# A change to a kernel

A Trainium2 kernel in Tile. Each change is traced through the code before it is run; then its result is given, and at the end why.

## The inputs

From the reference program:

~~~python
D_MODEL = 1024
BATCH = 1
SEQ = 512
DEPTH = 1
DEC_BATCH = 8
DEC_SEQ = 8
PAST_LEN = 1024
PAGE_SIZE = 128
N_DA_HEADS = 4
DA_DK = 64
DA_DV = 128
DA_WIDTH = N_DA_HEADS * DA_DV
QK_WIDTH = N_DA_HEADS * 2 * DA_DK
N_SG_GROUPS = 4
SG_CH = (D_MODEL - DA_WIDTH) // N_SG_GROUPS
SG_WIDTH = N_SG_GROUPS * SG_CH
CHUNK = 128
IN_WIDTH = 2 * QK_WIDTH + DA_WIDTH + 2 * SG_WIDTH
MIX_WIDTH = DA_WIDTH + SG_WIDTH
N_BUCKETS = 32
MAX_DISTANCE = 128
Q_BLOCK = 128
N_EXPERT_GROUPS = 4
EXPERTS_PER_GROUP = 4
N_EXPERTS = N_EXPERT_GROUPS * EXPERTS_PER_GROUP
TOP_K_IN_GROUP = 2
D_EXPERT = 512
N_MOD = 6
EPS = 1e-6
kernel_name = "hymba_diffattn_gmlp_hmoe_step"
_first_inputs = setup_inputs
_narrow_inputs = setup_inputs
~~~

The reference program's inputs, by name, type and shape:

~~~text
x_prompt: float32 [1, 512, 1024]
x_sample: float32 [8, 8, 1024]
c_prompt: float32 [1, 1024]
c_sample: float32 [8, 1024]
cache_k: float32 [80, 1, 128, 4, 128]
cache_v: float32 [80, 1, 128, 4, 128]
page_table: int32 [8, 8]
w_ada: float32 [1, 1024, 6144]
b_ada: float32 [1, 6144]
w_in: float32 [1, 1024, 2560]
w_o: float32 [1, 1024, 1024]
lam_q1: float32 [1, 64]
lam_k1: float32 [1, 64]
lam_q2: float32 [1, 64]
lam_k2: float32 [1, 64]
g_subln: float32 [1, 128]
rel_bias: float32 [32, 4]
g_sg_ln: float32 [1, 4, 128]
b_sg_ln: float32 [1, 4, 128]
w_s: float32 [1, 4, 128, 128]
b_s: float32 [1, 4, 128]
w_rg: float32 [1, 1024, 4]
b_rg: float32 [1, 4]
w_re: float32 [1, 1024, 16]
b_re: float32 [1, 16]
w_gate: float32 [1, 16, 1024, 512]
w_up: float32 [1, 16, 1024, 512]
w_down: float32 [1, 16, 512, 1024]
g_final: float32 [1024]
~~~

## The kernel

This version passes the check below. Parts that the changes do not touch are left out, as marked.

~~~python
import math
from contextlib import ExitStack
import numpy as np
import concourse.bass as bass
import concourse.tile as tile
from concourse import mybir
from concourse._compat import with_exitstack
F32 = mybir.dt.float32
F32R = mybir.dt.float32r
I32 = mybir.dt.int32
AF = mybir.ActivationFunctionType
ALU = mybir.AluOpType
AX = mybir.AxisListType
PSUM = bass.MemoryType.PSUM
DRAM = bass.MemoryType.DRAM
# ... lines 16 to 21 left out
W0P = 776
NBIG = 4
NMID = 6
NSMALL = NMID + 3
# ... lines 26 to 38 stand in the diff
    n = np.maximum(n, 0)
    nf = np.maximum(n, 1).astype(np.float32)
    large = MAX_EXACT + (np.log(nf / np.float32(MAX_EXACT)) / np.float32(np.log(128 / MAX_EXACT))
                         * np.float32(32 - MAX_EXACT)).astype(np.int32)
    large = np.minimum(large, 31)
    return np.where(n < MAX_EXACT, n, large)
class _Cols:
    def __init__(self):
        self.parts = []
        self.at = {}
        self.n = 0
    def add(self, name, a):
        a = np.asarray(a, np.float32)
        full = np.zeros((128, a.shape[1]), np.float32)
        full[:a.shape[0]] = a
        self.at[name] = (self.n, self.n + a.shape[1], a.shape[0])
        self.parts.append(full)
        self.n += a.shape[1]
def _constants():
# ... lines 58 to 73 left out
    c.add("pair", np.concatenate([row + 1, row + NTOK + 1], 1))
# ... lines 75 to 77 left out
    c.add("iota_e", np.tile(np.arange(16), (128, 1)))
# ... lines 79 to 102 left out
@with_exitstack
def step_kernel(ctx, tc, a, dbg=None):
    nc = tc.nc
    (x_prompt, x_sample, c_prompt, c_sample, cache_k, cache_v, page_table, w_ada, b_ada, w_in, w_o,
# ... lines 107 to 114 stand in the diff
    banks = ctx.enter_context(ExitStack())
    con = pool("con")
    dram = pool("dram", space=DRAM)
    def ring(p, n, tag):
# ... lines 119 to 128 left out
    vslot = ring(pool("rv", 3, first), 2048, "v")
# ... lines 130 to 141 left out
    def rows_of(row, n, parts=128):
        return bass.AP(tensor=row.tensor, offset=row.offset, ap=[[0, parts], [1, n]])
    blob = con.tile([128, _CONST.shape[1]], F32, name="blob")
    startt = vslot("startt")
    def C(name):
# ... lines 147 to 169 stand in the diff
        while live:
            ready = [done.get(s[1], math.inf) if not isinstance(s[1], float) else s[1] for s in live]
            n = next((n for n, t in enumerate(ready) if t <= clock), None)
            if n is None:
                clock = min(ready)
                assert clock < math.inf, [s[1] for s in live]
                continue
            try:
                wait = next(live[n][0])
                live[n][1] = clock + wait if isinstance(wait, (int, float)) else wait
# ... lines 180 to 192 left out
    for g in range(4):
        row = b_ada[0:1, g // 2 * 1024 + g % 2 * 128:]
        A.dma_start(bias0[32 * g:32 * g + 32],
                    bass.AP(tensor=row.tensor, offset=row.offset, ap=[[0, 32], [256, 4], [1, 128]]))
    ident, ones = C("ident"), C("ones")
    mhalf = con.tile([128, 8], F32, name="mhalf")
    G.memset(mhalf, -0.5)
    def rsqrt(src, parts, n, scale):
# ... lines 201 to 203 left out
        G.tensor_tensor(r[:parts, :n], t[:parts, :n], mhalf[:parts, :n], op=ALU.pow)
        return r[:parts, :n]
    def split(raw, h, l):
        A.copy(h, raw)
        return V.tensor_tensor(l, raw, h, op=ALU.subtract)
# ... lines 209 to 215 left out
    V.tensor_scalar(ce, ce, 1.0, None, op0=ALU.add)
# ... lines 217 to 219 left out
    def ada_rows(pm, n, tile_of):
        for k in range(8):
            for g in range(4):
                T.matmul(pm[32 * g:32 * g + 32, :n], cT[:, k, :], tile_of(k)[:, g * n:(g + 1) * n],
# ... lines 224 to 227 left out
    def ada_rest(j):
# ... lines 229 to 233 left out
        pm = bank("acc")
# ... lines 235 to 247 left out
        S.dma_start(m, bass.AP(tensor=row.tensor, offset=row.offset + 1024, ap=[[1024, 8], [0, 8], [1, 1024]])
                    if sample else rows_of(row, 1024))
# ... lines 250 to 254 left out
        A.activation(sq, xin[t], AF.Square, accum_out=ss)
        V.tensor_scalar(xin[t], xin[t], rsqrt(ss, 128, 1, 1.0 / D), None, op0=ALU.mult)
        for k2 in range(2):
# ... lines 258 to 276 left out
    def ada_first(q):
# ... lines 278 to 286 left out
        pm = bank("w")
        ada_rows(pm, 128, tile_of)
        ms = bias0[:, q]
        V.tensor_tensor(ms, pm[:, :128], ms, op=ALU.add)
# ... lines 291 to 297 left out
    def modulate(q):
# ... lines 299 to 307 left out
        G.tensor_tensor(h, h, scT[:, ks, 1:9, None].to_broadcast(sh4), op=ALU.mult)
        G.tensor_tensor(h, h, shT[:, ks, 1:9, None].to_broadcast(sh4), op=ALU.add)
        hv = h.rearrange("p k b q -> p k (b q)")
        A.copy(hs[:, ks, :64], hv)
        G.tensor_tensor(hs[:, ks, 64:], hv, hs[:, ks, :64], op=ALU.subtract)
    def mm3(out, x, w, first, last):
        T.matmul(out, x[0], w[0], start=first, stop=False)
        T.matmul(out, x[0], w[1], start=False, stop=False)
        T.matmul(out, x[1], w[0], start=False, stop=last)
    def mm2(out, x, w, first, last):
        T.matmul(out, x, w[0], start=first, stop=False)
# ... lines 319 to 322 left out
    G.memset(vsm[0][64:, :], 0.0)
# ... lines 324 to 326 left out
    def load_win(c, k2):
        raw = wpage("win")
        S.dma_start(raw.rearrange("p (k f) -> p k f", k=2),
                    w_in[0, k2 * 256:(k2 + 1) * 256, c * 512:(c + 1) * 512].rearrange("(k p) f -> p k f", p=128))
        return raw
    def weight_stream():
        todo = [(load_win, c, k2) for c in (4, 3) for k2 in range(4)] + [(load_wout, j) for j in range(8)]
        raw = [f(*x) for f, *x in todo[:2]]
        for n in range(len(todo)):
# ... lines 336 to 341 stand in the diff
    def z_steps(c, done, sample, load, ahead=None):
        acc = [bank("acc") for _ in range(4)]
        sb = bank("x")
        def prepare(k2):
            raw = load(c, k2)
# ... lines 347 to 349 left out
        if ahead is None:
            ws = [prepare(0)]
        for k2 in range(4):
            if ahead is not None:
                ws = ahead
                ws.append(next(load))
            elif k2:
                ws.append(prepare(k2))
            w = [[x[:, k * 512:(k + 1) * 512] for x in ws[-2 if ahead is not None else -1]] for k in range(2)]
            for k in (2 * k2, 2 * k2 + 1):
                for t in range(4):
                    cs = slice((k % 4) * 512 + t * 128, (k % 4) * 512 + (t + 1) * 128)
                    mm3(acc[t], (hh[k // 4][:, cs], hl[k // 4][:, cs]), w[k % 2], k == 0, k == 7)
                    if ahead is not None:
                        yield 0.0
            for k in (2 * k2, 2 * k2 + 1):
# ... lines 366 to 368 left out
        A.copy(lo[:64], sb[64:128, :])
        V.tensor_tensor(sample, sb[:64, :], lo[:64], op=ALU.add)
        for t in range(4):
            done(t, acc[t], A.copy if t % 2 else V.tensor_copy)
# ... lines 373 to 376 left out
    def z_heads(raw, h, scale, zTs):
        wh, wl = wpage("winh", F32R), wpage("winl", F32R)
        split(raw, wh, wl)
        pz, pzs = bank("acc"), bank("acc")
        for k in range(8):
            cs = slice((k % 4) * 512, (k % 4 + 1) * 512)
            wk = [x[:, k * 128:(k + 1) * 128] for x in (wh, wl)]
            T.matmul(pz, wk[0], hh[k // 4][:, cs], start=(k == 0), stop=False)
            T.matmul(pz, wk[0], hl[k // 4][:, cs], start=False, stop=False)
            T.matmul(pzs[:, :128], wk[0], hs[:, k], start=(k == 0), stop=False)
            T.matmul(pz, wk[1], hh[k // 4][:, cs], start=False, stop=(k == 7))
            T.matmul(pzs[:, :128], wk[1], hs[:, k], start=False, stop=(k == 7))
        z = half("zT")
        A.mul(z, pz, scale)
# ... lines 391 to 401 left out
    def attention_tables():
# ... lines 403 to 410 left out
        V.tensor_scalar(lam, lam, LAM_INIT, None, op0=ALU.add)
# ... lines 412 to 426 left out
        S.dma_start(hank, bass.AP(tensor=bwt.tensor, offset=bwt.offset + W0P, ap=[[1, 128], [WLEN, 4], [1, 256]]))
# ... lines 428 to 444 left out
        for j in range(2):
            pf = bank("w")
            T.matmul(pf, C("seld"), hdv[:, 4 * j:4 * j + 4, :], start=True, stop=True)
# ... lines 448 to 450 left out
        T.matmul(pf[:, :8], C("seld"), hdn, start=True, stop=True)
# ... lines 452 to 463 left out
    kvi = pd.tile([128, 8, 4], I32, name="kvi")
    def page_rows():
        pti = tiny([128, 8], "pti", I32, bufs=1)
        for i in range(8):
            pg_ = page_table[:, i:i + 1]
            S.dma_start(pti[16 * i:16 * i + 16], bass.AP(tensor=pg_.tensor, offset=pg_.offset, ap=[[0, 16], [8, 8]]))
        ptf = tiny([128, 8], "ptf", bufs=1)
        V.tensor_copy(ptf, pti)
        keep(V.scalar_tensor_tensor(kvi, ptf[:, :, None].to_broadcast([128, 8, 4]), 64.0,
                                    C("pid16")[:, None, :].to_broadcast([128, 8, 4]), op0=ALU.mult, op1=ALU.add))
    def gather(t, view, idx):
        G.indirect_dma_start(out=t, out_offset=None, in_=view,
                             in_offset=bass.IndirectOffsetOnAxis(ap=idx, axis=0))
        return t
    ck = cache_k.rearrange("n l (r h j) a d -> (n l r h) (j a d)", r=16, h=4)
    cv = cache_v.rearrange("n l (r h j) a d -> (n l r h) (j a d)", r=16, h=4)
    mxn = pd.tile([128, 8], F32, name="mxn")
    def decode_start():
# ... lines 482 to 490 left out
        V.reduce_max(mxn, snew, axis=AX.X)
# ... lines 492 to 498 left out
    def decode_all():
        kr, vr = ([[None] * 4 for _ in range(8)] for _ in range(2))
        def fetch(t, slot, view, b, ns):
# ... lines 502 to 508 stand in the diff
            for pair in range(2):
                for h in (2 * pair, 2 * pair + 1):
                    pk = bank("w")
                    for j in range(4):
                        T.transpose(pk[:, j * 128:(j + 1) * 128],
# ... lines 514 to 520 stand in the diff
                if h < 3:
                    keep(ins)
            yield 0.0
            V.tensor_tensor(P[:, hf * 512:(hf + 1) * 512], sp, biasD[:, hf * 512:(hf + 1) * 512], op=ALU.add)
            fetch(kr, kslot, ck, b + 1, (2 * hf, 2 * hf + 1))
            if hf == 0:
                fetch(vr, vslot, cv, b + 1, (0, 1))
        def softmax(b, P):
            Pn = tiny([128, 64], "Pn", bufs=2)
            mx = tiny([128, 1], "mxd")
            V.reduce_max(mx, P, axis=AX.X)
            V.tensor_scalar(mx, mx, mxn[:, b:b + 1], -1.0, op0=ALU.max, op1=ALU.mult)
            sm = tiny([128, 2], "smd")
            A.activation(P, P, AF.Exp, bias=mx, accum_out=sm[:, 0:1])
            A.activation(Pn, snew[:, b, :], AF.Exp, bias=mx, accum_out=sm[:, 1:2])
            st = tiny([128, 1], "std")
            V.tensor_tensor(st, sm[:, 0:1], sm[:, 1:2], op=ALU.add)
# ... lines 538 to 544 stand in the diff
            pa = bank("s")
            for j in range(8):
                T.matmul(pa[:, j * 32:(j + 1) * 32], P[:, j * 128:(j + 1) * 128], cb, start=True, stop=True)
            T.matmul(pa[:64, 256:288], Pn, cb, start=True, stop=True)
            aT = half("aTd")
            A.copy(aT[:, :256], pa[:, :256])
# ... lines 551 to 557 stand in the diff
                for h in range(4):
                    v = vr[b][j // 2][:, (j % 2) * 512 + h * 128:(j % 2) * 512 + (h + 1) * 128] if j < 8 else \
                        vsm[0][:, h * 128:(h + 1) * 128]
                    T.matmul(po[32 * h:32 * h + 32, :], aT[:, j * 32 + 8 * h:j * 32 + 8 * h + 32], v,
                             start=(j == 0), stop=(j == 8))
            fetch(vr, vslot, cv, b + 1, (2, 3))
            va = tiny([128, 1], "vad")
            A.activation(junk, po, AF.Square, accum_out=va)
# ... lines 566 to 572 stand in the diff
        fetch(kr, kslot, ck, 0, range(4))
        yield 0.0
        fetch(vr, vslot, cv, 0, range(4))
        before = None
        for b in range(8):
            P = page("Pd")
            yield from scores(b, 0, P)
            if before:
                yield from values(b - 1, *before)
            yield from scores(b, 1, P)
            before = softmax(b, P)
# ... lines 584 to 586 left out
        done["decoded"] = clock + 1.0
# ... lines 588 to 596 left out
    def prompt_scores(h, i, qT, kT):
        n = (i + 1) * 128
        near = min(n, 256)
        P = page("Pp").rearrange("p (m k) -> p m k", m=2)
# ... lines 601 to 604 left out
        for m in range(2):
            V.tensor_tensor(P[:, m, n - near:n], outs[m][:, n - near:n], biasP[:, h, 256 - near:], op=ALU.add)
            if n > near:
                A.activation(P[:, m, :n - near], outs[m][:, :n - near], AF.Identity, bias=far[:, h:h + 1])
        mx = tiny([128, 2], "mxp")
        V.reduce_max(mx, P[:, :, :n], axis=AX.X)
        V.tensor_scalar(mx, mx, -1.0, None, op0=ALU.mult)
        sm = tiny([128, 2], "smp")
        for m in range(2):
            A.activation(P[:, m, :n], P[:, m, :n], AF.Exp, bias=mx[:, m:m + 1], accum_out=sm[:, m:m + 1])
        V.reciprocal(sm, sm)
        V.tensor_tensor(sm[:, 1:2], sm[:, 1:2], nlam, op=ALU.mult)
        V.tensor_scalar(P[:, 0, :n], P[:, 0, :n], sm[:, 0:1], None, op0=ALU.mult)
        V.scalar_tensor_tensor(P[:, 0, :n], P[:, 1, :n], sm[:, 1:2], P[:, 0, :n], op0=ALU.mult, op1=ALU.add)
        return P
    def prompt_values(h, i, P, zv, o):
        n = (i + 1) * 128
        pa = bank("w")
        for j in range(i + 1):
            T.transpose(pa[:, j * 128:(j + 1) * 128], P[:, 0, j * 128:(j + 1) * 128], ident)
        aT = half("aTp")
        (A.copy if i % 2 else V.tensor_copy)(aT[:, :n], pa[:, :n])
# ... lines 627 to 630 left out
        A.copy(o[:, i, h * 128:(h + 1) * 128], po[:, :128])
# ... lines 632 to 651 left out
    def gate_tables():
# ... lines 653 to 670 left out
        T.matmul(pw[:64, :36], C("rep"), sgin, start=True, stop=True)
        V.tensor_copy(sgr, pw[:64, :36])
        for g in range(4):
            V.tensor_tensor(bd[:, g], sgr[:, 8 * g:8 * g + 8][:, None, :].to_broadcast([64, 8, 8]),
                            C("bm")[:, :, None].to_broadcast([64, 8, 8]), op=ALU.mult)
# ... lines 676 to 699 left out
    x1sd = dram.tile([64, 1024], F32, name="x1sd")
# ... lines 701 to 704 left out
    def router_tables():
        zero = half("zero")
        G.memset(zero, 0.0)
# ... lines 708 to 723 left out
    def mix_transposed(mg, m):
        for x in m:
            x.append(pslot("m", F32R))
        for k in range(4):
            pm = bank("acc")
# ... lines 729 to 735 stand in the diff
        return raw
    def z_cols(j, zT):
        return zT[j // 4][:, (j % 4) * 512:(j % 4 + 1) * 512]
    def residual(j, xs_, zT):
# ... lines 740 to 742 left out
        A.copy(z_cols(j, zT), px)
    def out_cols(j, w, m, zT):
        pz = bank("acc")
        for k in range(8):
            o = slice((k % 4) * 512, (k % 4 + 1) * 512)
            wk = [x[:, k * 128:(k + 1) * 128] for x in w]
            T.matmul(pz, wk[0], m[0][k // 4][:, o], start=(k == 0), stop=False)
            T.matmul(pz, wk[0], m[1][k // 4][:, o], start=False, stop=False)
            T.matmul(pz, wk[1], m[0][k // 4][:, o], start=False, stop=(k == 7))
            yield 0.0
        z = z_cols(j, zT)
        V.scalar_tensor_tensor(z, pz, modT[:, 0, j:j + 1], z, op0=ALU.mult, op1=ALU.add)
        sq = sqs[0] if j == 0 else half("sq2")
        A.activation(sq, z, AF.Square)
        if 0 < j < 7:
            V.tensor_tensor(sqs[0], sqs[0], sq, op=ALU.add)
        if j == 7:
            sqs.append(sq)
    def router_prompt():
# ... lines 762 to 764 left out
        V.reduce_sum(lg0, sh.rearrange("p k e -> p e k"), axis=AX.X)
# ... lines 766 to 768 left out
    def logits_half(k2, zT):
        pl = bank("s")
        for k in range(4):
            T.matmul(pl[32 * k:32 * k + 32, :], wk[:, 4 * k2 + k, :], zT[k2][:, k * 512:(k + 1) * 512],
                     start=True, stop=not (k2 and k % 3 == 0))
        if k2:
            for k, sq in ((0, sqs[0]), (3, sqs[1])):
                T.matmul(pl[32 * k:32 * k + 32, :], C("sumc"), sq, start=False, stop=True)
            V.tensor_tensor(lgT[0], pl, lgT[0], op=ALU.add)
        else:
            lgT.append(half("lgT"))
            V.tensor_copy(lgT[0], pl)
    def logits_prompt():
        pl = bank("x")
        for o in range(4):
            T.matmul(pl[:, 21 * o:21 * o + 21], lgT[0][:, o * 128:(o + 1) * 128], C("selg"), start=True, stop=True)
# ... lines 785 to 791 left out
    def norm_rows(o, r, x, zT, diag):
        for k2 in range(2):
            pm = bank("acc")
            for k in range(4):
                T.matmul(pm[:, k * 128:(k + 1) * 128], zT[k2][:, k * 512 + o * 128:k * 512 + (o + 1) * 128],
                         diag[:, (4 * k2 + k) * 128:(4 * k2 + k + 1) * 128], start=True, stop=True)
            A.activation(x.rearrange("t (k d) -> t d k", k=8)[:, k2 * 64:(k2 + 1) * 64, :],
                         pm.rearrange("t (d k) -> t d k", k=8), AF.Copy, scale=r[:, o:o + 1])
        G.dma_start(h2d[rows_at(o)[0], :], x, accum_op=ALU.add)
    def sum_rows(o, zT):
        for k2 in range(2):
            pm = bank("acc")
# ... lines 804 to 810 stand in the diff
        load_x(4, x)
        pm = bank("w")
        for k in range(4):
            T.transpose(pm[:, k * 64:(k + 1) * 64], mgs[:, k * 128:(k + 1) * 128], ident[:64, :64])
        A.copy(mT[:, :256], pm[:, :256])
        yield 1.0
        yield ("wo", 7)
        pz = bank("w")
        for k in range(8):
            for cc in range(2):
                T.matmul(pz[64 * cc:64 * cc + 64, :], osT[:, k, :] if k < 4 else mT[:, (k - 4) * 64:(k - 3) * 64],
                         wo[k][:, cc * 512:(cc + 1) * 512],
# ... lines 823 to 825 left out
        A.copy(hi[:64], pz[64:128, :])
        for cc, z in enumerate((pz[:64], hi[:64])):
            cs = slice(cc * 512, (cc + 1) * 512)
            tm = half("gm")
            keep(V.tensor_tensor(tm[:64], z, g1[:, cs], op=ALU.mult))
            V.tensor_tensor(x[:64, cs], x[:64, cs], tm[:64], op=ALU.add)
        rows, p = rows_at(4)
        S.dma_start(x1sd, x[:p])
# ... lines 834 to 843 left out
        for k2 in range(2):
            pm = bank("w")
            for k in range(4):
                kk = k2 * 4 + k
                T.transpose(pm[:, k * p:(k + 1) * p], hp[:p, kk * 128:(kk + 1) * 128], ident[:p, :p])
            A.copy(hT[:, k2 * 4:k2 * 4 + 4, :p], pm[:, :4 * p].rearrange("p (k t) -> p k t", k=4))
# ... lines 850 to 859 left out
    def route():
# ... lines 861 to 863 left out
        def first_max(v, rows, name):
            b4 = [128, 5, rows, 4]
            m, mm, eq = tl([rows], name + "m"), tl([rows], name + "x"), tl([rows, 4], name + "e")
            V.reduce_max(m, v, axis=AX.X)
            V.tensor_tensor(eq, v, m[:, :, :, None].to_broadcast(b4), op=ALU.is_equal)
            V.tensor_tensor(eq, eq, C("pri")[:, None, None, :].to_broadcast(b4), op=ALU.mult)
            V.reduce_max(mm, eq, axis=AX.X)
            V.tensor_tensor(eq, eq, mm[:, :, :, None].to_broadcast(b4), op=ALU.is_equal)
# ... lines 872 to 889 left out
        V.tensor_tensor(d2, d2, og, op=ALU.mult)
        V.reduce_sum(e2, d2, axis=AX.X)
        A.activation(e2, e2, AF.Exp)
        gp = tl([], "gp")
        V.reduce_sum(gp, d, axis=AX.X)
        V.reciprocal(gp, gp)
        rr = tl([], "rr")
        V.tensor_scalar(rr, e2, 1.0, None, op0=ALU.add)
# ... lines 898 to 901 left out
        V.tensor_tensor(wtl, wts, wth, op=ALU.subtract)
        yield
    s16 = [128, 16, 16]
    def st(shape, name, dt=F32):
# ... lines 906 to 912 stand in the diff
    idxt, idxd = ([con.tile([128, n], I32, name=f"{x}{i}") for i, n in enumerate(NCOL)] for x in ("idxt", "idxd"))
    rowf = [con.tile([128, 4, n], F32, name=f"rowf{i}") for i, n in enumerate(NCOL)]
    dup = con.tile([128, 4, NSMALL], F32, name="dup")
    idxs = con.tile([128, NSMALL], I32, name="idxs")
    FAR = 128.0 * NJOB
    def positions():
        pp = bank("x")[:, :96].rearrange("p (t e) -> p t e", e=16)
        T.matmul(pp, C("before"), M, start=True, stop=False)
# ... lines 921 to 923 left out
    def pair_rows(slot, ncol, ring):
        se = tiny([128, 2, 5, 16], "se", bufs=1)
        V.tensor_tensor(se, E, slot[:, None].to_broadcast([128, 2, 5, 16]), op=ALU.mult)
        slots, sjf, srf = (tiny([128, 2, 5], x, bufs=1) for x in ("slots", "sjf", "srf"))
        V.reduce_sum(slots, se, axis=AX.X)
        sj = tiny([128, 2, 5], "sj", I32, bufs=1)
        V.tensor_copy(sj, slots)
        V.tensor_scalar(sj, sj, 7, None, op0=ALU.logical_shift_right)
        V.tensor_copy(sjf, sj)
        V.scalar_tensor_tensor(srf, sjf, -128.0, slots, op0=ALU.mult, op1=ALU.add)
        n = 10 * ncol
        b4 = [128, 2, 5, ncol]
        cols = lambda x: x[:, :n].rearrange("p (j t n) -> p j t n", j=2, t=5)
        eq, op = cols(half("eq")), cols(half("op", F32R))
        V.tensor_tensor(eq, C("iota_j")[:, None, None, :ncol].to_broadcast(b4), sjf[:, :, :, None].to_broadcast(b4),
                        op=ALU.is_equal)
        V.tensor_tensor(op, eq, C("pair").rearrange("p (j t) -> p j t", j=2)[:, :, :, None].to_broadcast(b4),
                        op=ALU.mult)
        orows = []
        for t, k in ((1, 4), (0, 1)):
            orow = ring("orow", F32R).rearrange("p (j t r) -> p j t r", j=2, t=4)[:, :, :k]
            sh = [128, 2, k, 128]
            V.tensor_tensor(orow, C("iota_r")[:, None, None, :].to_broadcast(sh),
                            srf[:, :, t:t + k, None].to_broadcast(sh), op=ALU.is_equal)
            orows += [(orow[:p, j, m], j, t + m) for p in (128 if t else 64,) for m in range(k) for j in range(2)]
        pp = bank("x")
        def sums(out, values):
            for orow, j, t in orows:
                T.matmul(out, orow, values[:orow.shape[0], j, t], start=(t == 1 and j == 0), stop=(t == 0 and j == 1))
        sums(pp[:, :ncol], op)
        def weights(row):
            ow = half("ow", F32R)[:, :2 * n].rearrange("p (j t s n) -> p j t s n", j=2, t=5, s=2)
            for i, w in enumerate((wth, wtl)):
                V.tensor_tensor(ow[:, :, :, i, :], eq, w.rearrange("p t j -> p j t")[:, :, :, None].to_broadcast(b4),
                                op=ALU.mult)
            sums(pp[:, 128:128 + 2 * ncol], ow.rearrange("p j t s n -> p j t (s n)"))
            m = row.shape[1]
            V.tensor_copy(row, pp[:, 128:128 + m])
            V.tensor_tensor(row, pp[:, 128 + ncol:128 + ncol + m], row, op=ALU.add)
        return pp[:, :ncol], weights
    def write_lists(pair, i):
        n = NCOL[i]
        pair = pair[:, :n]
        pd1, pd2 = (tiny([128, 24], x, bufs=1)[:, :n] for x in ("pd1", "pd2"))
        V.tensor_scalar(pd1, pair, float(NTOK), -float(NTOK), op0=ALU.is_gt, op1=ALU.mult)
        V.scalar_tensor_tensor(pd1, pair, -1.0, pd1, op0=ALU.add, op1=ALU.add)
        V.tensor_scalar(idxt[i], pd1, 0.0, None, op0=ALU.max)
        V.tensor_scalar(pd2, pair, 0.0, C("trash"), op0=ALU.is_equal, op1=ALU.mult)
        V.tensor_tensor(rowf[i][:, 3], pd1, pd2, op=ALU.add)
        V.tensor_copy(idxd[i], rowf[i][:, 3])
        V.tensor_scalar(rowf[i][:, 1], pd1, 512.0, None, op0=ALU.is_ge)
        V.tensor_scalar(rowf[i][:, 2], pd1, 512.0, None, op0=ALU.is_lt)
    def order_experts():
        pos = positions()
        key = st([128, 16], "key")
# ... lines 979 to 984 stand in the diff
        V.tensor_scalar(big, rank, float(NBIG), 192.0, op0=ALU.is_lt, op1=ALU.mult)
        V.scalar_tensor_tensor(base, rank, float(NBIG), rank, op0=ALU.min, op1=ALU.add)
        V.tensor_tensor(cap, cap, capm, op=ALU.add)
        V.tensor_tensor(cap, cap, big, op=ALU.add)
        slot = tiny([128, 5, 16], "slot", bufs=1)
        s5 = [128, 5, 16]
# ... lines 991 to 1007 stand in the diff
            V.scalar_tensor_tensor(idxs[:, lo:hi], dup[:, 3, lo:hi], 128.0 / p, C("tile")[:, lo:hi],
                                   op0=ALU.mult, op1=ALU.add)
    def list_over():
        pos = tiny([128, 6, 16], "pos", bufs=1)
        V.tensor_copy(pos, positions())
        over = st([128, 16], "over")
        V.tensor_tensor(over, pos[:, 5, :], cap, op=ALU.subtract)
        nj, nj1 = st([128, 16], "nj"), st([128, 16], "nj1")
        V.tensor_scalar(nj, over, 0.0, None, op0=ALU.is_gt)
# ... lines 1017 to 1020 left out
        V.tensor_tensor(work16, C("iota_e")[:, None, :].to_broadcast(s16), C("iota_e")[:, :, None].to_broadcast(s16),
                        op=ALU.is_lt)
        V.tensor_tensor(work16, work16, nj[:, None, :].to_broadcast(s16), op=ALU.mult)
        ob = st([128, 16], "ob")
        V.reduce_sum(ob, work16, axis=AX.X)
        tot = st([128, 1], "tot")
        V.reduce_sum(tot, nj, axis=AX.X)
        V.tensor_copy(toti, tot)
        yield
        slot = tiny([128, 5, 16], "slot", bufs=1)
        s5 = [128, 5, 16]
        V.tensor_tensor(slot, pos[:, :5], cap[:, None, :].to_broadcast(s5), op=ALU.is_lt)
        V.scalar_tensor_tensor(slot, slot, FAR, pos[:, :5], op0=ALU.mult, op1=ALU.add)
        shift = st([128, 16], "shift")
        V.scalar_tensor_tensor(shift, ob, 128.0, cap, op0=ALU.mult, op1=ALU.subtract)
        V.tensor_tensor(slot, slot, shift[:, None, :].to_broadcast(s5), op=ALU.add)
        pair, weights = pair_rows(slot, NOVER, page)
        write_lists(pair, 1)
        yield
        weights(rowf[1][:, 0])
        yield
        oe = st([128, 16], "oe")
        V.tensor_tensor(oe, ob, nj, op=ALU.add)
        s24 = [128, NOVER, 16]
        ge, le2 = (half(x)[:, :NOVER * 16].rearrange("p (a b) -> p a b", a=NOVER) for x in ("ge", "le2"))
        ij = C("iota_j")[:, :NOVER, None].to_broadcast(s24)
# ... lines 1047 to 1049 left out
        V.tensor_tensor(ge, ge, le2, op=ALU.mult)
        V.tensor_tensor(ge, ge, C("iota_e")[:, None, :].to_broadcast(s24), op=ALU.mult)
        oeid = st([128, NOVER], "oeid")
        V.reduce_sum(oeid, ge, axis=AX.X)
        V.scalar_tensor_tensor(idxo, oeid[:, :, None].to_broadcast([128, NOVER, 2]), 256.0,
                               C("pid2")[:, None, :].to_broadcast([128, NOVER, 2]), op0=ALU.mult, op1=ALU.add)
    wgv = w_gate.rearrange("l e (p h k) f -> (l e p h) (k f)", p=128, h=2)
    wuv = w_up.rearrange("l e (p h k) f -> (l e p h) (k f)", p=128, h=2)
    wdv = w_down.rearrange("l e (p h k) f -> (l e p h) (k f)", p=128, h=2)
    raw_order = "vvvvv" + RING * 20
# ... lines 1060 to 1070 stand in the diff
        G.indirect_dma_start(out=xg[:p], out_offset=None, in_=h2d[:, :],
                             in_offset=bass.IndirectOffsetOnAxis(ap=idxt[0][:p, j:j + 1], axis=0))
        return xg
    def put(y, idx, parts=1):
        G.indirect_dma_start(out=x1d[:, :].rearrange("n (g c) -> (n g) c", g=parts), out_offset=bass.IndirectOffsetOnAxis(ap=idx, axis=0), in_=y, in_offset=None,
# ... lines 1076 to 1079 left out
            h, l = wpage("weh", F32R), wpage("wel", F32R)
            split(raw[:, q * 1024:(q + 1) * 1024], h, l)
            out.append((h, l))
        return out
# ... lines 1084 to 1092 stand in the diff
                for k in range(4):
                    kk = 4 * k2 + k
                    T.transpose(px[:, k * 128:(k + 1) * 128], xg[:, kk * 128:(kk + 1) * 128], ident)
# ... lines 1096 to 1101 stand in the diff
                yield
# ... lines 1103 to 1113 stand in the diff
            A.activation(sg, pz[0][b], AF.Silu)
            V.scalar_tensor_tensor(he.rearrange("t (k f) -> t f k", k=4), pz[1][b].rearrange("t (f k) -> t f k", k=4),
                                   rowf[0][:, 0, js[b]:js[b] + 1], sg.rearrange("t (f k) -> t f k", k=4),
                                   op0=ALU.mult, op1=ALU.mult)
# ... lines 1118 to 1123 left out
        for hf in range(2):
            yield
            w = halves(raws[r, 4 + hf])
            if hf == 0:
                py = [[bank("acc"), bank("acc")] for _ in range(n)]
            for k in range(2):
                kk = 2 * hf + k
                for b in range(n):
                    for cc in range(2):
                        mm3(py[b][cc], [es[b][:, o + kk * 128:o + (kk + 1) * 128] for o in (0, 512)],
                            [x[:, cc * 512:(cc + 1) * 512] for x in w[k]], kk == 0, kk == 3)
        ys = [page("y") for _ in range(n)]
        for b in range(n):
            g2 = g2p
            if b == 0:
                g2 = ys[b]
                A.activation(g2, g2p, AF.Identity, scale=rowf[0][:, 2, js[b]:js[b] + 1],
                             bias=rowf[0][:, 1, js[b]:js[b] + 1])
# ... lines 1142 to 1145 left out
        for b in range(n):
            put(ys[b], idxd[0][:, js[b]:js[b] + 1])
        yield
    def small_job(r, j):
# ... lines 1150 to 1152 left out
        xg = load_tokens(j, p)
        yield
        px = bank("w")
        for k in range(8):
            T.transpose(px[:, k * p:(k + 1) * p], xg[:p, k * 128:(k + 1) * 128], ident[:p, :p])
        xT = half("xT")
        A.copy(xT[:, :w], px[:, :w])
        for hf in range(2):
            yield
            if hf == 0:
                pz = bank("acc")
            for k in range(4):
                kk = 4 * hf + k
                for g in range(tiles):
                    up, c = divmod(g, tiles // 2)
                    T.matmul(pz[p * g:p * g + p, :w], xT[:, kk * p:(kk + 1) * p],
                             raws[r, 2 * up + hf][:, k * 512 + c * w:k * 512 + (c + 1) * w], start=(kk == 0), stop=(kk == 7))
        sg, he = half("sg"), half("he")
        A.activation(sg[64:128, :w], pz[0:64, :w], AF.Silu)
        V.scalar_tensor_tensor(he[:64, :w].rearrange("t (k f) -> t f k", k=4),
                               pz[64:128, :w].rearrange("t (f k) -> t f k", k=4), dup[64:128, 0, n:n + 1],
# ... lines 1174 to 1182 left out
        py = bank("acc")
# ... lines 1184 to 1189 left out
        A.activation(y, g2x[tiles], AF.Identity, scale=dup[:, 2, n:n + 1], bias=dup[:, 1, n:n + 1])
# ... lines 1191 to 1211 left out
    for _ in first_z:
# ... lines 1213 to 1224 left out
    for h in range(4):
# ... lines 1226 to 1241 left out
        if h == 2:
            ada_rest(3)
            G.memset(qbd, 0.0)
            page_rows()
            decoding = decode_all()
            next(decoding)
    router_prompt()
    first.close()
# ... lines 1250 to 1253 left out
    def bulk():
        nonlocal late, modt, diag, gf, g2p, g2s, x1s, g2x
        zvs = pslot("zvs").rearrange("p (t f) -> p t f", t=4)
        zu = pslot("zu").rearrange("p (t f) -> p t f", t=4)
        weights = weight_stream()
        ws = [next(weights)]
        yield from z_steps(4, lambda t, pz, ev: ev(zvs[:, t, :], pz), vsm[1], weights, ws)
        norms = [lambda t=t: lnorm(zvs[:, t, :], 128) for t in range(4)] + [lambda: lnorm(vsm[1], 64)]
        norms += [lambda t=t: subln(mgA[:, t, :], 128) for t in range(4)]
        for n, wait in enumerate(z_steps(3, lambda t, pz, ev: ev(zu[:, t, :], pz), mgs, weights, ws)):
            if n % 3 == 2 and norms:
                norms.pop(0)()
            yield wait
# ... lines 1267 to 1272 left out
        modt = ring(pool("mx", 5, late, side="right", reuse_waits="tile"), 1024, "m")
        sh2, diag = load_mod(modt("sh2"), "sh2", False), modt("diag")
        V.tensor_tensor(diag.rearrange("p (k f) -> p k f", k=8), ident[:, None, :].to_broadcast([128, 8, 128]),
                        modT[:, 2, :, None].to_broadcast([128, 8, 128]), op=ALU.mult)
        sqs.append(pool("sqs", 1, late, side="right").tile([128, 512], F32, name="sqs"))
        x1 = pslot("x1")
        xr.extend(load_x(o, x) for o, x in enumerate((x1[:, :1024], x1[:, 1024:], modt("x1"), modt("x1"))))
        hp = page("h2p")
        A.copy(hp.rearrange("t (k d) -> t d k", k=8), sh2.rearrange("t (d k) -> t d k", k=8))
        A.dma_start(h2d[0:512, :].rearrange("(o t) d -> t o d", o=4), hp[:, None, :].to_broadcast([128, 4, 1024]))
        yield from mix_transposed(zu, m)
        zT.extend([pslot("zT"), pslot("zT")])
        residual(0, xr, zT)
        for j in range(8):
            if j < 7:
                ws.append(next(weights))
                residual(j + 1, xr, zT)
            yield from out_cols(j, ws[8 + j], m, zT)
            if j == SPJ:
                logits_half(0, zT)
                yield 0.0
        e = [pslot("end") for _ in range(3)]
        gf, g2p, g2s, x1s = e[0][:, :1024], e[0][:, 1024:], e[1][:64, :1024], e[1][:64, 1024:]
        g2x = {2: e[2][:, :512], 4: e[2][:, 512:768]}
# ... lines 1297 to 1303 stand in the diff
                S.dma_start(x[p * g:p * g + p], rows_of(modd[MOD["g2"], 0:1, g * c:(g + 1) * c], c, p))
        done["last"] = clock + 1.4
# ... lines 1306 to 1335 stand in the diff
        g1, sc2, sh2 = (load_mod(t(nm)[:64], nm, True) for nm, t in (("g1", page), ("sc2", page), ("sh2", modt)))
        yield from second_sample(wo, page("x1s"), g1, sc2, sh2)
        decode.close()
        vslot = ring(pool("rv", 5, rv), 2048, "v")
        act0 = ring(pool("ra0", 2, rv, reuse_waits="tile"), 1024, "a")
        done["sampled"] = clock
    big = [(r, (n,)) for r in range(NBIG) for n in range(6)]
    small = [(r, ns) for r in range(NBIG, NBIG + NSMALL) for ns in ((0, 2), (1, 3), (4, 5))]
    plan, used, keys = [], [], {}
    at = len(big) + len(small)
    for i in range(at):
        n = at - LAST
        m = FIRST * 6 // FB
        late_big = (i + 1 - m) * (6 * NBIG - 6) // (n - m) > (i - m) * (6 * NBIG - 6) // (n - m)
        r, ns = (big if (i % FIRST < FB if i < m else i < n and late_big) else small).pop(0)
        keys.setdefault(r, []).append(i)
        new = [(r, n) for n in ns if r > 0 or n >= AHEAD]
# ... lines 1353 to 1361 stand in the diff
            if nm in dbg:
                S.dma_start(dbg[nm], t_)
    events = []
    def add(key, fn):
        events.append((key, len(events), fn))
    def add_job(gen, keys):
        step = lambda: next(gen)
# ... lines 1369 to 1371 left out
            add(k, step)
        add(keys[-1] + 1.6, step)
    for q, ks in keys.items():
        add_job(big_job(q, (2 * q, 2 * q + 1)) if q < NBIG else small_job(q, q + NBIG), ks)
# ... lines 1376 to 1383 stand in the diff
        while events and events[-1][0] < key:
            events.pop()[2]()
    late.close()
    open_banks(acc=6, w=2)
# ... lines 1388 to 1392 left out
    lp = ctx.enter_context(tc.tile_pool(name="loop", bufs=1, reuse_waits="tile"))
    nover = nc.values_load(toti[0:1, 0:1], min_val=0, max_val=NOVER)
    with tc.For_i(0, nover, 1) as i:
        io = lp.tile([128, 4], I32, name="io")
        V.tensor_copy(io[:, 0:2], idxo[:, bass.ds(i, 1), :].rearrange("p a h -> p (a h)"))
        V.tensor_copy(io[:, 2:3], idxt[1][:, bass.ds(i, 1)])
        V.tensor_copy(io[:, 3:4], idxd[1][:, bass.ds(i, 1)])
        fo = lp.tile([128, 3], F32, name="fo")
        V.tensor_copy(fo[:, :, None], rowf[1][:, 0:3, bass.ds(i, 1)])
        xg = lp.tile([128, 1024], F32, name="lxg")
        G.indirect_dma_start(out=xg, out_offset=None, in_=h2d[:, :],
                             in_offset=bass.IndirectOffsetOnAxis(ap=io[:, 2:3], axis=0))
        lxT = lp.tile([128, 1024], F32, name="lxT")
        for k2 in range(2):
            px = bank("w")
            for k in range(4):
                kk = 4 * k2 + k
                T.transpose(px[:, k * 128:(k + 1) * 128], xg[:, kk * 128:(kk + 1) * 128], ident)
            A.copy(lxT[:, k2 * 512:(k2 + 1) * 512], px)
        def stream(view, hf):
            return gather(lp.tile([128, 2048], F32, name="lraw", bufs=2), view, io[:, hf:hf + 1])
        pz = []
        for view in (wgv, wuv):
            pz.append(bank("acc"))
            for hf in range(2):
                raw = stream(view, hf)
                for k in range(4):
                    kk = 4 * hf + k
                    T.matmul(pz[-1], lxT[:, kk * 128:(kk + 1) * 128], raw[:, k * 512:(k + 1) * 512],
                             start=(kk == 0), stop=(kk == 7))
        sg = lp.tile([128, 512], F32, name="lsg")
        A.activation(sg, pz[0], AF.Silu)
        he = xg[:, :512]
        V.scalar_tensor_tensor(he.rearrange("t (k f) -> t f k", k=4), pz[1].rearrange("t (f k) -> t f k", k=4),
# ... lines 1427 to 1431 left out
        py = [bank("ms"), bank("ms")]
        for hf in range(2):
            raw = stream(wdv, hf)
            for k in range(2):
                kk = 2 * hf + k
                for cc in range(2):
                    T.matmul(py[cc], sg[:, kk * 128:(kk + 1) * 128],
                             raw[:, k * 1024 + cc * 512:k * 1024 + cc * 512 + 512],
                             start=(kk == 0), stop=(kk == 3))
        A.activation(lxT, g2p, AF.Identity, scale=fo[:, 2:3], bias=fo[:, 1:2])
# ... lines 1442 to 1455 left out
        A.activation(y, x, AF.Square, accum_out=s3[:p])
# ... lines 1457 to 1476 left out
def kernel(**inputs):
# ... lines 1478 to 1480 left out
    arrays, args = {}, []
    given = [(name, np.ascontiguousarray(inputs[name])) for name in _INS]
    given += [("consts", _CONST), ("start", _START)]
    for name, a in given:
        arrays[f"in_{name}_dram"] = a
        args.append(nc.dram_tensor(f"in_{name}_dram", a.shape, mybir.dt.from_np(a.dtype), kind="ExternalInput").ap())
    for i, (shape, dtype) in enumerate(_OUTS):
        dt = mybir.dt.from_np(np.dtype(dtype))
        args.append(nc.dram_tensor(f"out_{i}_dram", shape, dt, kind="ExternalOutput").ap())
# ... lines 1490 to 1493 left out
~~~

## The check

Each version is built for the chip and then run in the instruction-level simulator with its race detector on. The run must end, and the outputs must be finite and agree with the reference within bounds. A version can fail by a data race, a semaphore race, a deadlock, NaN or inf, wrong values, a read of memory that it has not written, or a refusal by the build. The simulator fills memory that was never written with NaN and refuses most reads of bytes that still belong to an earlier tile. Tile gives a tile its slot at its first write; tiles of one tag take their slots in the order in which the code first writes them, while other ready work may be reordered; a deadlock over slots is found when the kernel is built.

## Change 1, to the kernel above

~~~diff
--- before.py
+++ after.py
@@ -26,13 +26,13 @@
 NSTAT = 2 * NBIG + NSMALL
 NOVER = 24
 NJOB = NSTAT + NOVER
-AHEAD = 5
+AHEAD = 6
 FIRST = 5
 FB = 2
 SPJ = 6
 TK = 7.4
 RING = 'pvpvpvpvv'
-HURRY = 1
+EARLY = 2
 LAST = 6
 MAX_EXACT = 16
 def _bucket(n):
@@ -107,8 +107,18 @@
      lam_q1, lam_k1, lam_q2, lam_k2, g_subln, rel_bias, g_sg_ln, b_sg_ln, w_s, b_s, w_rg, b_rg,
      w_re, b_re, w_gate, w_up, w_down, g_final, consts, start,
      y_prompt, y_sample, nk_prompt, nv_prompt, nk_sample, nv_sample, nsgv_sample) = a
-    V, A, G, S = nc.vector, nc.scalar, nc.gpsimd, nc.sync
     keep = tc.keep_in_program_order
+    pins = {"pe": False, "all": False}
+    class InOrder:
+        def __init__(self, engine):
+            self.engine = engine
+        def __getattr__(self, name):
+            op = getattr(self.engine, name)
+            def call(*args, **kw):
+                ins = op(*args, **kw)
+                return keep(ins) if pins["all"] and ins is not None else ins
+            return call
+    V, A, G, S = (InOrder(e) for e in (nc.vector, nc.scalar, nc.gpsimd, nc.sync))
     def pool(name, bufs=1, stack=ctx, **kw):
         return stack.enter_context(tc.tile_pool(name=name, bufs=bufs, **kw))
     front, early, decode, first = (ctx.enter_context(ExitStack()) for _ in range(4))
@@ -147,23 +157,21 @@
         table, at = (startt, _AT_START) if name in _AT_START else (blob, _AT)
         lo, hi, rows = at[name]
         return table[:rows, lo:hi]
-    clock, loaded, done, pinned = 0.0, 0.0, {}, False
+    clock, loaded, done = 0.0, 0.0, {}
     def on_pe(op, out, a, *rest, **kw):
         nonlocal clock
         rows, n = out.shape[0], math.prod(out.shape[1:])
         clock += max(n, 32) / 2400 * (1 if a.dtype == F32R else 4 * min(rows, 128) / 128 if rows in (32, 64) else 4 if op is
                                       nc.tensor.matmul else 2)
         ins = op(out, a, *rest, **kw)
-        if pinned:
-            keep(ins)
-        return ins
+        return keep(ins) if pins["pe"] else ins
     class T:
         matmul = staticmethod(lambda *a, **kw: on_pe(nc.tensor.matmul, *a, **kw))
         transpose = staticmethod(lambda *a, **kw: on_pe(nc.tensor.transpose, *a, **kw))
     def arrival(us):
         nonlocal loaded
         loaded = max(loaded, clock) + us
-        return loaded + 2.0
+        return loaded + 3.0
     def in_turn(*streams):
         nonlocal clock
         live = [[g, 0.0] for g in streams]
@@ -336,6 +344,7 @@
             wh, wl = wpage("winh", F32R), wpage("winl", F32R)
             keep(split(raw[n], wh, wl))
             if n + 2 < len(todo):
+                arrival(1.75)
                 f, *x = todo[n + 2]
                 raw.append(f(*x))
             yield wh, wl
@@ -502,7 +511,7 @@
             if b < 8:
                 for n in ns:
                     t[b][n] = gather(slot("kvraw"), view, kvi[:, b, n:n + 1])
-                    done["kv", b, n, view is cv] = arrival(1.46)
+                    done["kv", b, n, view is cv] = arrival(1.75)
         def scores(b, hf, P):
             yield ("kv", b, 2 * hf + 1, False)
             kts = []
@@ -514,7 +523,7 @@
                                     kr[b][2 * hf + j // 2][:, (j % 2) * 512 + h * 128:(j % 2) * 512 + (h + 1) * 128], ident)
                     kts.append(half("ktr"))
                     (V.tensor_copy if h % 2 else A.copy)(kts[-1], pk)
-                yield 1.1
+                yield 1.8
             sp = bank("s")
             for h in (3, 2, 0, 1):
                 ins = T.matmul(sp[32 * h:32 * h + 32, :], qbd[:, b, h, :], kts[h], start=True, stop=True)
@@ -538,7 +547,7 @@
             V.reciprocal(st, st)
             cb = tiny([128, 32], "cbd", bufs=2)
             V.tensor_scalar(cb, C("cmask"), st, cfac, op0=ALU.mult, op1=ALU.mult)
-            done["P", b] = clock + 5.5
+            done["P", b] = clock + 7.0
             return P, Pn, cb
         def values(b, P, Pn, cb):
             yield ("P", b)
@@ -551,7 +560,7 @@
             V.tensor_copy(aT[:64, 256:288], pa[:64, 256:288])
             G.memset(aT[64:128, 256:288], 0.0)
             G.memset(aT[:, 288:312], 0.0)
-            yield 0.9
+            yield 1.6
             yield ("kv", b, 3, True)
             po = bank("s")[:, :128]
             for j in range(9):
@@ -566,7 +575,7 @@
             rs = rsqrt(va, 128, 1, 1.0 / 128)
             on = half("ond")[:, :128]
             V.scalar_tensor_tensor(on, po, rs, gsub, op0=ALU.mult, op1=ALU.mult)
-            yield 2.9
+            yield 4.5
             pt = bank("s")[:, :128]
             T.transpose(pt, on, ident)
             V.tensor_copy(osT[:, :, 8 * b:8 * b + 8], pt.rearrange("p (h x) -> p h x", h=4)[:, :, :8])
@@ -729,7 +738,7 @@
             for t in range(4):
                 T.transpose(pm[:, t * 128:(t + 1) * 128], mg[:, t, k * 128:(k + 1) * 128], ident)
             split(pm, *(x[-1][:, k * 512:(k + 1) * 512] for x in m))
-            yield 0.0
+            yield 0.4
     def load_wout(j):
         raw = wpage("wo")
         S.dma_start(raw.rearrange("p (k f) -> p k f", k=8), w_o[0, :, j * 128:(j + 1) * 128].rearrange("(k p) f -> p k f", p=128))
@@ -804,7 +813,7 @@
             for k in range(4):
                 T.transpose(pm[:, k * 128:(k + 1) * 128], zT[k2][:, k * 512 + o * 128:k * 512 + (o + 1) * 128], ident)
             x1 = half("x1")
-            (V.tensor_copy if k2 else A.copy)(x1, pm)
+            A.copy(x1, pm)
             S.dma_start(x1d[rows_at(o)[0], k2 * 512:(k2 + 1) * 512], x1)
     def second_sample(wo, x, g1, sc2, sh2):
         mT = half("msT")
@@ -906,7 +915,8 @@
         return mid.tile(shape, dt, name=name)
     work16 = mid.tile(s16, F32, name="work16")
     rank, base, cap = (st([128, 16], n) for n in ("rank", "base", "cap"))
-    eidi = [con.tile([128, 16], I32, name="eidi") for _ in range(2)]
+    eidi = con.tile([128, 16], I32, name="eidi")
+    eid0 = con.tile([128, 1], I32, name="eid0")
     idxo = con.tile([128, NOVER, 2], I32, name="idxo")
     toti = con.tile([128, 1], I32, name="toti")
     NCOL = (NSTAT, NOVER)
@@ -979,6 +989,10 @@
         V.scalar_tensor_tensor(key, pos[:, 5, :], 16.0, C("rev_e"), op0=ALU.mult, op1=ALU.add)
         V.tensor_tensor(work16, key[:, None, :].to_broadcast(s16), key[:, :, None].to_broadcast(s16), op=ALU.is_gt)
         V.reduce_sum(rank, work16, axis=AX.X)
+        first = st([128, 17], "first")
+        V.scalar_tensor_tensor(first[:, :16], rank, 0.0, C("iota_e"), op0=ALU.is_equal, op1=ALU.mult)
+        V.reduce_sum(first[:, 16:], first[:, :16], axis=AX.X)
+        V.tensor_copy(eid0, first[:, 16:])
         big, capm = st([128, 16], "big"), st([128, 16], "capm")
         V.tensor_scalar(cap, rank, float(NBIG + NSMALL), 32.0, op0=ALU.is_lt, op1=ALU.mult)
         V.tensor_scalar(capm, rank, float(NBIG + NMID), 32.0, op0=ALU.is_lt, op1=ALU.mult)
@@ -991,17 +1005,16 @@
         V.tensor_tensor(slot, pos[:, :5], cap[:, None, :].to_broadcast(s5), op=ALU.is_ge)
         V.scalar_tensor_tensor(slot, slot, FAR, pos[:, :5], op0=ALU.mult, op1=ALU.add)
         V.scalar_tensor_tensor(slot, base[:, None, :].to_broadcast(s5), 128.0, slot, op0=ALU.mult, op1=ALU.add)
+        yield
+        pair, weights = pair_rows(slot, NSTAT + NSTAT % 2, modt)
+        write_lists(pair, 0)
+        yield
         V.tensor_tensor(work16, rank[:, None, :].to_broadcast(s16), C("iota_e")[:, :, None].to_broadcast(s16),
                         op=ALU.is_equal)
         V.tensor_tensor(work16, work16, C("iota_e")[:, None, :].to_broadcast(s16), op=ALU.mult)
-        eid = st([128, 16], "eid")
-        V.reduce_sum(eid, work16, axis=AX.X)
-        V.tensor_copy(eidi[0], eid)
-        yield 4.0
-        pair, weights = pair_rows(slot, NSTAT + NSTAT % 2, modt)
-        write_lists(pair, 0)
+        V.reduce_sum(first[:, :16], work16, axis=AX.X)
+        V.tensor_copy(eidi, first[:, :16])
         weights(rowf[0][:, 0])
-        V.tensor_copy(eidi[1], eid)
         for p, lo, hi in ((64, 0, NMID), (32, NMID, NSMALL)):
             for g in range(0, 128, p):
                 V.tensor_copy(dup[g:g + p, :, lo:hi], rowf[0][:p, :, 2 * NBIG + lo:2 * NBIG + hi])
@@ -1060,11 +1073,10 @@
     raws, experts = {}, {}
     def load_half(r, n):
         slot = {"p": pslot, "v": vslot}[raw_order[len(raws)]]
-        late_ = -1 if len(raws) < AHEAD else len(raws) - AHEAD >= HURRY
-        if (r, late_) not in experts:
-            experts[r, late_] = nc.values_load(eidi[max(late_, 0)][0:1, r:r + 1], engines=[mybir.EngineType.SP], min_val=0, max_val=15)
+        if r not in experts:
+            experts[r] = nc.values_load(eidi[0:1, r:r + 1] if r else eid0[0:1], engines=[mybir.EngineType.SP], min_val=0, max_val=15)
         raws[r, n] = slot("wraw")
-        w = (w_gate, w_up, w_down)[n // 2][0, bass.ds(experts[r, late_], 1)].rearrange("e (p h k) f -> (e p) h (k f)", p=128, h=2)
+        w = (w_gate, w_up, w_down)[n // 2][0, bass.ds(experts[r], 1)].rearrange("e (p h k) f -> (e p) h (k f)", p=128, h=2)
         S.dma_start(raws[r, n], w[:, n % 2])
     def load_tokens(j, p):
         xg = page("xg")
@@ -1084,9 +1096,9 @@
     def big_job(r, js):
         n = len(js)
         xs2 = []
-        xgs = [load_tokens(j, 128) for j in js]
-        yield
-        for xg in xgs:
+        xgs = [load_tokens(j, 128) for j in js] if r else xg0
+        yield
+        def tokens(xg):
             xh, xl = act1("xh", F32R), act1("xl", F32R)
             for k2 in range(2):
                 px = bank("w")
@@ -1096,6 +1108,8 @@
                 o = slice(k2 * 512, (k2 + 1) * 512)
                 split(px, xh[:, o], xl[:, o])
             xs2.append((xh, xl))
+        for xg in xgs[:n if r else 1]:
+            tokens(xg)
         pz = [[], []]
         for j in range(2):
             for hf in range(2):
@@ -1103,11 +1117,16 @@
                 w = halves(raws[r, 2 * j + hf])
                 if hf == 0:
                     pz[j] = [bank("acc") for _ in range(n)]
-                for k in range(4):
+                start_ = r + j + hf == 0
+                for k, b in [(k, b) for b in range(n) for k in range(4)] if start_ else \
+                        [(k, b) for k in range(4) for b in range(n)]:
                     kk = 4 * hf + k
-                    for b in range(n):
-                        mm3(pz[j][b], [x[:, kk * 128:(kk + 1) * 128] for x in xs2[b]],
-                            [x[:, (k % 2) * 512:(k % 2 + 1) * 512] for x in w[k // 2]], kk == 0, kk == 7)
+                    if b == len(xs2):
+                        tokens(xgs[b])
+                    mm3(pz[j][b], [x[:, kk * 128:(kk + 1) * 128] for x in xs2[b]],
+                        [x[:, (k % 2) * 512:(k % 2 + 1) * 512] for x in w[k // 2]], kk == 0, kk == 7)
+                if start_:
+                    pins["pe"] = pins["all"] = False
         es = []
         for b in range(n):
             sg, he = half("sg"), half("he")
@@ -1297,7 +1316,6 @@
         S.dma_start(gf, rows_of(g_final, 1024))
         load_mod(g2p, "g2", False)
         load_mod(g2s, "g2", True)
-        S.dma_start(x1s, x1sd)
         for n, x in g2x.items():
             for g in range(n):
                 c, p = D // n, 128 // n
@@ -1306,30 +1324,33 @@
     def load_wo(k, slot):
         wo.append(slot("wo"))
         S.dma_start(wo[k], w_o[0, k * 128:(k + 1) * 128, :])
-        done["wo", k] = arrival(1.46)
+        done["wo", k] = arrival(1.75)
     def prompt_chain():
         yield "last"
+        yield "sampled"
+        pins["all"] = True
         logits_half(1, zT)
-        yield 1.0
         r = logits_prompt()
-        yield 0.0
-        yield "sampled"
         routing = route()
         next(routing)
         for o in range(2):
             norm_rows(o, r, xr[o], zT, diag)
         lists = order_experts()
-        wait = next(lists)
-        for rn in [(0, n) for n in range(AHEAD)] + plan[:HURRY]:
-            load_half(*rn)
+        next(lists)
+        for n in range(EARLY):
+            load_half(0, n)
         for o in range(2, 4):
             norm_rows(o, r, xr[o], zT, diag)
+        next(lists)
+        xg0.extend(load_tokens(j, 128) for j in range(2))
         next(routing)
-        yield wait
         for _ in lists:
             pass
         for o in range(4):
             sum_rows(o, zT)
+        S.dma_start(x1s, x1sd)
+        for n in range(EARLY, AHEAD):
+            load_half(0, n)
     def sample_chain():
         nonlocal vslot, act0
         yield "decoded"
@@ -1353,9 +1374,10 @@
         plan += new
         used += [i] * len(new)
     late = modt = diag = act0 = gf = g2p = g2s = x1s = g2x = None
-    zT, xr, wo, lgT, sqs = [], [], [], [], []
+    zT, xr, wo, lgT, sqs, xg0 = [], [], [], [], [], []
     rv = ctx.enter_context(ExitStack())
     open_banks(acc=4, w=2, s=1, x=1)
+    pins["pe"] = True
     in_turn(sample_chain(), prompt_chain(), decoding, bulk())
     if dbg is not None:
         for nm, t_ in (("L", L), ("idxt", idxt[1]), ("idxo", idxo), ("toti", toti)):
@@ -1376,8 +1398,8 @@
     more = list_over()
     for n in range(6):
         add(at / 2 + 2 * n, lambda: next(more, None))
-    for i, rn in enumerate(plan[HURRY:]):
-        add(used[max(i + HURRY - 10, 0)] - 0.3, lambda rn=rn: load_half(*rn))
+    for i, rn in enumerate(plan):
+        add(used[max(i - 10, 0)] - 0.3, lambda rn=rn: load_half(*rn))
     events.sort()
     events.reverse()
     def until(key):
~~~

### Trace

1. The hunks in order.
 - Constants: `AHEAD` 5 to 6, `HURRY` removed, `EARLY = 2` added.
 - `pins` and `InOrder` wrap V, A, G and S. `pinned` becomes `pins["pe"]`.
 - `arrival` gives 3.0, `arrival(1.75)` is added in the weight stream, and several yields grow.
 - `sum_rows` uses `A.copy` for both halves.
 - `eidi` becomes one tile, `eid0` [128,1] is new, and `first` [128,17] replaces `eid`.
 - `order_experts` is re-cut by its yields.
 - `load_half` keys `experts` by r alone.
 - `big_job` takes `xg0` for r = 0 and delays the second `tokens`.
 - The x1s load moves from `bulk` to `prompt_chain`, which is reordered.
 - Pins are switched on before `in_turn` and in `prompt_chain`. The plan loads lose the HURRY offset.

2. The wrapper. `call` returns `keep(ins)` or `ins`. Does `keep` return the instruction? `on_pe` now returns `keep(ins)`, and `scores` does `if h < 3: keep(ins)` on that value. No printed line shows what `keep` returns, so this rests on the builder. In the pinned-all section, return values of V, A, G and S are discarded apart from the one that `split` passes on. Methods fetched unbound, as in `(A.copy if i % 2 else V.tensor_copy)`, still give callables. Open only at the return value.

3. PE pinned in `in_turn`. Can program order on PE block itself? The condition is a PE instruction that needs, itself or through the writer of an operand, a slot whose last use is, or depends on, a later PE instruction.
 - The `s` tag has one bank. `scores` writes `sp`, then executes `yield 0.0`, then reads it with V. Suppose that `logits_half` wrote its `pl` into `s` during that yield. Its matmul would then wait for the V add of `sp`, and that add depends on no later PE work, only on `sp`, `biasD` and P. V is not pinned there, so the add runs.
 - `values` reads `pa` by copies before its `yield 1.6`, and reads `po` by Square and the later multiply before `yield 4.5`. No s tile is left waiting on later PE work.
 - `z_steps` holds four acc banks; bulk is a single stream, and `done(t, acc[t], ...)` empties them before the next four.
 - In `scores(b, 0)`, `fetch(vr, vslot, cv, b + 1, (0, 1))` is emitted before `values(b - 1)`. If v slots are full, the gather waits on reads by `values(b - 1)`, which do not need that gather. G is unpinned then, so its memsets can pass it.
 No cycle is found.

4. Pins on all engines. `prompt_chain` sets `pins["all"]` after "last" and "sampled". From there it never yields, so every instruction until the release is emitted by it or by the events. Is each slot demand in that stretch met by earlier code?
 - modt has 5 slots: sh2, diag, two x1, and the sample sh2. Two orow tiles are wanted in `pair_rows`, now after `norm_rows` for o = 2 and 3. The prompt sh2 was last read by the copy into hp, and the sample sh2 by `second_sample`; both are past. Two slots are free.
 - Bank x: `positions` is read into `key` and `slot` before the first yield, then `pair_rows` takes `pp` and holds it through `weights`. Between the two trips that hold these calls run only `load_tokens` and `next(routing)`, whose printed lines use no bank.
 - Half tiles `eq` and `op` are taken in `pair_rows`, and `eq` stays live until `weights` has read it; nothing printed between takes a half, and `sum_rows` comes later.
 - vslot is the fresh ring of 5 from `sample_chain`: loads 0 to 4 fill it, and load 5 is 'p' by `raw_order[5]`.
 So the stretch is feasible in program order.

5. Data of the re-cut lists. First trip: `rank`, then `first[:, :16]` = (rank == 0) times iota, summed into column 16 and copied into `eid0`. The key holds 16 times the count plus `rev_e`, so ranks are distinct and exactly one expert matches. The sum is that expert's number. `load_half(0, 0)` reads `eid0[0:1]`, a [1,1] tile, after this write. `first` is a local name, so the ExitStack `first` is untouched.
 Second trip: `pair_rows` reads E before the second `next(routing)`. Is E complete then? `positions` already needs M after the first `next(routing)`. The lines that write E are left out; M is used by the expert counts and the printed tail of `route` after them is the softmax weight work. No printed line contradicts E being ready.
 Third trip: `weights` reads `wth` and `wtl`, written by the second `next(routing)`, which is called before `for _ in lists`. `eidi` is written from `first[:, :16]` before any r ≥ 1 load. `work16` is rewritten only after `reduce_sum(rank, ...)`. Closed for the weights, with E unseen.

6. `xg0`. `load_tokens` gathers from h2d through `idxt[0][:p, j:j + 1]`. `write_lists(pair, 0)` in the second trip writes it. The h2d rows come from `A.dma_start(h2d...)`, the four accumulating `norm_rows` DMAs and the sample rows, all emitted before. The DMA page of the Trainium skill says that placing DMAs on one queue does not order their data and that a completion wait is needed; h2d is a tracked Tile tensor and the readers follow the writers in code, so Tile puts that wait. Closed.

7. x1s. `S.dma_start(x1s, x1sd)` now runs after "sampled", so x1sd is written by `second_sample` beforehand. Its target is half of `e[1]`, allocated in bulk before "last". The move makes the order stronger.

8. `load_half` counts. AHEAD 6 puts (0,0) to (0,5) first. With `r > 0 or n >= AHEAD`, the plan holds no r = 0 entry, so nothing loads twice and all six exist. The register `experts[0]` serves n = 0 to 5 and holds the same expert as `eidi` column 0.
 After that: plan index 0 is (4,0), load 6, 'v', first used at i = 2; (0,0) is used at i = 0 and frees a v slot. (4,1) is load 8 and gets the slot of (0,1). (4,4) is load 10, 'v', with (4,0) spent at i = 2. Is the unpinned order needed here? `used[0] - 0.3` is 1.7, after the i = 0 event clears the pins. Before the change the third v load of r = 4 faced the same held tiles (0,2), (0,3) and (0,4). No new cycle.

9. `big_job(0)`. The start step has r + j + hf = 0, and later steps give at least 1. `xs2` has one entry; the pairs run b = 0 with k 0..3, then b = 1. At b = 1, `b == len(xs2)` is 1 == 1, so `tokens(xgs[1])` runs once, and `len` becomes 2. Each b has its own acc bank, and kk = 0 starts it, so the accumulation groups stay separate, as the PSUM page of the Trainium skill requires of a `first_mm` that clears a whole bank. The px tiles use tag w. Of the token tiles, the matmuls for b = 0 need only the first xh and xl, so the pinned order does not make them wait for the second `tokens`. Pins clear at the end of this step.

10. Left-out uses. A line that still reads `HURRY`, or assigns `pinned`, would matter; none is printed. An assignment to `pinned` in the same scope would be inert. The space barely changes: `first` is 4 bytes larger than `eid`, the two `eidi` tiles shared one slot, which stays, and `eid0` adds a 4-byte tile.

11. Forecast. No failure follows from the printed lines. The riskiest new access is `pair_rows` reading E before the second `next(routing)`; M, needed by the earlier `positions`, points to E being ready. Pinning PE through the interleaved streams is the next risk, closed by the V read of `sp` that needs no later PE work. The version is expected to pass; if it fails, a slot deadlock from the pinned order is likeliest.

Verdict before the run: it passes the check (chance of passing: 70 in 100).

### Result

The version passed the check.

## Why change 1 passed

A near version produced NaN or inf:

~~~text
NonfiniteError: x1sd_275 has 65536 nan elements, 100%
~~~

From that version to this one:

~~~diff
--- before.py
+++ after.py
@@ -1317,5 +1317,4 @@
         load_mod(g2p, "g2", False)
         load_mod(g2s, "g2", True)
-        S.dma_start(x1s, x1sd)
         for n, x in g2x.items():
             for g in range(n):
@@ -1350,4 +1349,5 @@
         for o in range(4):
             sum_rows(o, zT)
+        S.dma_start(x1s, x1sd)
         for n in range(EARLY, AHEAD):
             load_half(0, n)
~~~

The fragile place is the read of the DRAM tile `x1sd`. `second_sample` writes it with `S.dma_start(x1sd, x[:p])`, and `x1s` is filled from it. Both lines come from separate generators that `in_turn` interleaves by estimated clock, so which is emitted first depends on the waits. Tile can only order a read after a write that the code has already issued.

The near version kept `S.dma_start(x1s, x1sd)` in `bulk`, which no `yield "sampled"` guards. Its message names `x1sd_275` with 65536 NaN elements, 100%. That is 64 × 1024, the whole tile, so the load was reached before any row had been stored. The two versions differ only in where this load stands.

Here it follows `sum_rows` in `prompt_chain`, past `yield "sampled"`. `sample_chain` sets `done["sampled"]` only after `yield from second_sample(...)`, so the store is always emitted first and Tile orders the load behind it. The rule comes from the check's NaN fill and the message; the ordering comes from the code.

The earlier passing kernel also had the load in `bulk`. There the shorter waits, such as 0.9 and 2.9 in `values` against 1.6 and 4.5 now, likely let the store be emitted first.

On a chip. No chip run of this version is shown, and a pass in the simulator leaves that open.

The trace in hindsight. The forecast was right. Step 7 decided it: the load now runs after "sampled". Step 7 understates the move, since in the near version nothing put the store before the load at all, and step 11 ranks the read of E as riskiest instead. The pass settles what step 2 left open about the value `keep` returns, the pinned order of steps 3 and 4, and E being ready in step 5. Steps 4, 5 and 10 leaned on left-out lines, and step 2 on the builder, whose code is not printed.

To carry over. When a change alters the waits of interleaved generators, check every DRAM tile that one generator writes and another reads: the code must make sure that the read is emitted after the write, for example by a wait on the writer's event, as `yield "sampled"` gives `x1sd`, and not merely by a favourable clock estimate.
